# A change to a kernel

A Trainium2 kernel in Tile. Each change is traced through the code before it is run; then its result is given, and at the end why.

## The inputs

From the reference program:

~~~python
D_MODEL = 2048
BATCH = 1
SEQ = 256
DEPTH = 1
N_MEM = 256
HG_HEADS = 16
HG_KDIM = 128
HG_VDIM = 128
D_HG = HG_HEADS * HG_KDIM
D_HG_V = HG_HEADS * HG_VDIM
M2_HEADS = 32
M2_HEADDIM = 64
D_M2 = M2_HEADS * M2_HEADDIM
M2_GROUPS = 8
M2_DSTATE = 128
M2_CONV = 4
D_XBC = D_M2 + 2 * M2_GROUPS * M2_DSTATE
CHUNK = 64
XA_HEADS = 4
XA_HEADDIM = D_MODEL // XA_HEADS
D_FF = 5632
FFN_CONV = 3
NORM_EPS = 1e-6
M2_NORM_EPS = 1e-5
LB_FLOOR = 1e-30
IN_SPLITS = (D_HG, D_HG, D_HG_V, D_HG_V, D_M2, D_XBC, M2_HEADS, D_MODEL, D_MODEL)
N_IN = D_HG + D_HG + D_HG_V + D_HG_V + D_M2 + D_XBC + M2_HEADS + D_MODEL + D_MODEL
kernel_name = "hybrid_hgrn2_mamba2_gated_xattn_convglu"
_drawn_inputs = setup_inputs
def setup_inputs(seed: int = 0) -> dict:
    key = jax.random.key(seed)
    ks = jax.random.split(key, 32)
    L = DEPTH
    f32 = jnp.float32
    def nrm(k, shape, scale):
        return jax.random.normal(k, shape, f32) * scale
    dt0 = jnp.exp(jax.random.uniform(ks[8], (L, M2_HEADS), f32) * (math.log(0.1) - math.log(0.001))
                  + math.log(0.001))
    return {
        "x": nrm(ks[0], (BATCH, SEQ, D_MODEL), 1.0),
        "mem": nrm(ks[1], (BATCH, N_MEM, D_MODEL), 1.0),
        "mix_norm_g": 1.0 + nrm(ks[2], (L, D_MODEL), 0.02),
        "w_in": nrm(ks[3], (L, D_MODEL, N_IN), D_MODEL ** -0.5),
        "hg_lb_logits": 1.0 + nrm(ks[4], (L, D_HG), 0.3),
        "hg_norm_g": 1.0 + nrm(ks[5], (L, D_HG_V), 0.02),
        "m2_conv_w": nrm(ks[6], (L, M2_CONV, D_XBC), M2_CONV ** -0.5),
        "m2_conv_b": nrm(ks[7], (L, D_XBC), 0.02),
        "m2_dt_bias": dt0 + jnp.log(-jnp.expm1(-dt0)),
        "m2_A_log": jnp.log(jax.random.uniform(ks[9], (L, M2_HEADS), f32, 1.0, 16.0)),
        "m2_D": 1.0 + nrm(ks[10], (L, M2_HEADS), 0.1),
        "m2_norm_g": 1.0 + nrm(ks[11], (L, D_M2), 0.02),
        "w_branch_hg": nrm(ks[12], (L, D_HG_V, D_MODEL), D_HG_V ** -0.5),
        "w_branch_m2": nrm(ks[13], (L, D_M2, D_MODEL), D_M2 ** -0.5),
        "w_out": nrm(ks[14], (L, D_MODEL, D_MODEL), D_MODEL ** -0.5),
        "mem_norm_g": 1.0 + nrm(ks[15], (D_MODEL,), 0.02),
        "xa_norm_g": 1.0 + nrm(ks[16], (L, D_MODEL), 0.02),
        "xa_wq": nrm(ks[17], (L, D_MODEL, D_MODEL), D_MODEL ** -0.5),
        "xa_wkv": nrm(ks[18], (L, D_MODEL, 2 * D_MODEL), D_MODEL ** -0.5),
        "xa_wo": nrm(ks[19], (L, D_MODEL, D_MODEL), D_MODEL ** -0.5),
        "ffn_norm_g": 1.0 + nrm(ks[20], (L, D_MODEL), 0.02),
        "ffn_w_up": nrm(ks[21], (L, D_MODEL, 2 * D_FF), D_MODEL ** -0.5),
        "ffn_conv_w": nrm(ks[22], (L, FFN_CONV, D_FF), FFN_CONV ** -0.5),
        "ffn_conv_b": nrm(ks[23], (L, D_FF), 0.02),
        "ffn_w_down": nrm(ks[24], (L, D_FF, D_MODEL), D_FF ** -0.5),
        "final_norm_g": 1.0 + nrm(ks[25], (D_MODEL,), 0.02),
    }
def setup_inputs(seed=0):
    import zlib
    import numpy as np
    out = dict(_drawn_inputs(seed))
    spreads = {}
    factors = {'hg_norm_g': 5.746,
     'm2_conv_b': 4.096,
     'm2_norm_g': 6.069,
     'mem_norm_g': 8.0,
     'xa_norm_g': 8.0,
     'ffn_norm_g': 4.325,
     'ffn_conv_b': 6.233,
     'final_norm_g': 2.725}
    for name, (base, spread) in spreads.items():
        noise = np.random.default_rng([zlib.crc32(name.encode()), seed]).standard_normal(out[name].shape)
        drawn = base * np.exp(spread * noise) if base else spread * noise
        out[name] = __import__('jax').numpy.asarray(drawn.astype(out[name].dtype))
    for name, factor in factors.items():
        out[name] = (out[name] * factor).astype(out[name].dtype)
    return out
~~~

## The kernel

This version passes the check below.

~~~python
from contextlib import ExitStack
import numpy as np
import concourse.bass as bass
import concourse.tile as tile
from concourse import mybir
from concourse._compat import with_exitstack
F32 = mybir.dt.float32
F32R = mybir.dt.float32r
I32 = mybir.dt.int32
U8 = mybir.dt.uint8
AF = mybir.ActivationFunctionType
ALU = mybir.AluOpType
AX = mybir.AxisListType
PSUM = bass.MemoryType.PSUM
DRAM = bass.MemoryType.DRAM
P = 128
T = 256
D = 2048
KD = D // P
FF = 5632
KF = FF // P
FP = 4
FPK = KF // FP
HEADS = 16
GROUPS = 8
EPS = 1e-6
M2_EPS = 1e-5
LN2 = 0.6931471805599453
LEVELS = (1, 2, 4, 8, 16, 32, 64)
PCOLS = {}
_off = 0
for _n, _w in (("mem_g", KD), ("mix_g", KD), ("xa_g", KD), ("ffn_g", KD), ("fin_g", KD),
               ("hg_g", KD), ("m2_g", KD), ("lb", KD), ("m2_cw", 128), ("m2_cb", 32),
               ("m2_d", KD), ("f_cw", KF * 3), ("f_cb", KF), ("dtb", 1), ("alog", 1)):
    PCOLS[_n] = (_off, _w)
    _off += _w
NPAR = _off
SMALL = 5
B = 32
MASKW = SMALL * B
CONSTW = P + T + P + B
@with_exitstack
def hybrid_trunk(ctx, tc, xT, memT, par, cst, msk, w_ka, w_va, w_hg, w_hv, w_ghg, w_bhg, w_dt,
                 w_m2, w_gm2, w_bm2, w_out, w_q, w_o, w_up, w_dn, outT):
    nc = tc.nc
    V, S, G, PE = nc.vector, nc.scalar, nc.gpsimd, nc.tensor
    cp = ctx.enter_context(tc.tile_pool(name="cp", bufs=1))
    dp = ctx.enter_context(tc.tile_pool(name="dp", bufs=1, space=DRAM))
    big = ctx.enter_context(tc.tile_pool(name="big", bufs=1))
    wp = ctx.enter_context(tc.tile_pool(name="wp", bufs=3))
    pj = ctx.enter_context(tc.tile_pool(name="pj", bufs=4, space=PSUM))
    pl = ctx.enter_context(tc.tile_pool(name="pl", bufs=2, space=PSUM))
    pm_ = ctx.enter_context(tc.tile_pool(name="pmisc", bufs=2, space=PSUM))
    nc.scalar.preload_act_table_set("natural_log_exp_and_others")
    order = [w_ka[n] for n in range(KD)]
    for h in range(HEADS):
        if h % 4 == 0:
            order += [w_hv[h // 4, i] for i in range(4)]
        order += [w_hg[h, i] for i in range(3)]
    order += [w_dt[0]] + [w_m2[0, i] for i in range(6)]
    for n in range(KD):
        order += [w_ghg[n], w_bhg[n]]
    for g in range(1, GROUPS):
        order += [w_m2[g, i] for i in range(6)]
    NF = 3
    order += [w_gm2[n] for n in range(NF)]
    for n in range(KD):
        if n + NF < KD:
            order.append(w_gm2[n + NF])
        order.append(w_bm2[n])
    order += [w_out[n] for n in range(KD)]
    order += [w_q[n] for n in range(KD)]
    order += [w_va[g, i] for g in range(4) for i in range(4)]
    order += [w_o[n] for n in range(KD)]
    order += [w_up[c, i] for c in range(KF) for i in range(2)]
    order += [w_dn[n, i] for n in range(KD) for i in range(FP)]
    AHEAD = 2
    WB = 5
    ready = []
    state = {"issued": 0, "used": 0}
    def halves(w, c, d):
        raw, cols, parts = w
        half = (cols // 256) * 128
        a, b = (0, half) if c < half else (half, cols)
        if c == a:
            hi = wp.tile([P, 1024], F32R, name="hi", bufs=WB)
            lo = wp.tile([P, 1024], F32R, name="lo", bufs=WB)
            parts.append((a, b, hi, lo))
        _, _, hi, lo = parts[-1]
        S.copy(out=hi[:, c - a:d - a], in_=raw[:, c:d])
        V.tensor_tensor(out=lo[:, c - a:d - a], in0=raw[:, c:d],
                        in1=hi[:, c - a:d - a].bitcast(F32), op=ALU.subtract)
    def fetch(pool=wp, name="raw", bufs=3):
        src = order[state["issued"]]
        state["issued"] += 1
        w = (pool.tile([P, 2048], F32, name=name, bufs=bufs), src.shape[1], [])
        return src, w
    def issue():
        src, w = fetch()
        cols = w[1]
        nc.sync.dma_start(out=w[0][:, 0:cols], in_=src)
        half = (cols // 256) * 128
        halves(w, 0, half)
        halves(w, half, cols)
        ready.append(w[2])
    background = []
    def step():
        for gen in list(background):
            if next(gen, False) is False:
                background.remove(gen)
    def drain():
        while background:
            step()
    def prefetch(ahead):
        while state["issued"] < min(state["used"] + ahead, len(order)):
            issue()
    def weights():
        step()
        prefetch(1 + AHEAD)
        state["used"] += 1
        return viewer(ready.pop(0))
    def viewer(parts):
        def view(j, width):
            for a, b, hi, lo in parts:
                if a <= j * width < b:
                    o = j * width - a
                    return hi[:, o:o + width], lo[:, o:o + width]
        return view
    def mm_pair(ps, w, j, hl, first, last):
        wh, wl = w(j, P)
        if last:
            PE.matmul(ps[:, 0:T], lhsT=wl, rhs=hl[:, 0:T], start=False, stop=False)
            PE.matmul(ps, lhsT=wh, rhs=hl, start=first, stop=True)
        else:
            PE.matmul(ps, lhsT=wh, rhs=hl, start=first, stop=False)
            PE.matmul(ps[:, 0:T], lhsT=wl, rhs=hl[:, 0:T], start=False, stop=False)
    def mm_three(ps, w, j, hl, first, last):
        wh, wl = w(j, P)
        PE.matmul(ps[:, 0:T], lhsT=wh, rhs=hl[:, 0:T], start=first, stop=False)
        PE.matmul(ps[:, 0:T], lhsT=wh, rhs=hl[:, T:2 * T], start=False, stop=False)
        PE.matmul(ps[:, 0:T], lhsT=wl, rhs=hl[:, 0:T], start=False, stop=last)
    def project(hl):
        w = weights()
        ps = pj.tile([P, 512], F32, name="proj")
        for k in range(KD):
            mm_pair(ps, w, k, hl[:, k, :], k == 0, k == KD - 1)
        return ps
    def project_tok(hl):
        ps = [pj.tile([P, 512], F32, name="proj") for _ in range(2)]
        for i in range(4):
            w = weights()
            for j in range(4):
                k = 4 * i + j
                wh, wl = w(j, 512)
                for g in range(2):
                    x1 = hl[:, k, g * P:(g + 1) * P]
                    x2 = hl[:, k, T + g * P:T + (g + 1) * P]
                    PE.matmul(ps[g], lhsT=x1, rhs=wh, start=(k == 0), stop=False)
                    PE.matmul(ps[g], lhsT=x1, rhs=wl, start=False, stop=False)
                    PE.matmul(ps[g], lhsT=x2, rhs=wh, start=False, stop=(k == KD - 1))
        return ps
    def join(pool, ps, out):
        tmp = pool.tile([P, T], F32, name="jt", bufs=2)
        S.copy(out=tmp, in_=ps[:, T:2 * T])
        V.tensor_tensor(out=out, in0=ps[:, 0:T], in1=tmp, op=ALU.add)
    def join_add(pool, ps, res, out):
        tmp = pool.tile([P, T], F32, name="jt", bufs=2)
        V.tensor_tensor(out=out, in0=ps[:, 0:T], in1=res, op=ALU.add)
        S.copy(out=tmp, in_=ps[:, T:2 * T])
        V.tensor_tensor(out=out, in0=out, in1=tmp, op=ALU.add)
    def split_scaled(dst, src, g):
        S.activation(out=dst[:, 0:T], in_=src, func=AF.Copy, scale=g)
        V.scalar_tensor_tensor(out=dst[:, T:2 * T], in0=src, scalar=g, in1=dst[:, 0:T].bitcast(F32),
                               op0=ALU.mult, op1=ALU.subtract)
    def split(dst, src):
        S.copy(out=dst[:, 0:T], in_=src)
        V.tensor_tensor(out=dst[:, T:2 * T], in0=src, in1=dst[:, 0:T].bitcast(F32), op=ALU.subtract)
    def rsqrt(out, ps, scale, eps_t):
        S.activation(out=out, in_=ps, func=AF.Ln, bias=eps_t, scale=scale)
        S.activation(out=out, in_=out, func=AF.Exp, scale=-0.5)
    def sumsq(pool, acc, src, first):
        if first:
            S.activation(out=acc, in_=src, func=AF.Square)
        else:
            sq = pool.tile([P, T], F32, name="sq", bufs=2)
            S.activation(out=sq, in_=src, func=AF.Square)
            V.tensor_tensor(out=acc, in0=acc, in1=sq, op=ALU.add)
    def row_rsqrt(pool, out, acc):
        ps = pm_.tile([P, 512], F32, name="misc")
        PE.matmul(ps[:, 0:T], lhsT=ones, rhs=acc, start=True, stop=True)
        rsqrt(out, ps[:, 0:T], 1.0 / D, eps_t)
    def col_rsqrt(out, acc):
        ps = pm_.tile([P, 512], F32, name="misc")
        for g in range(2):
            PE.matmul(ps[:, g:g + 1], lhsT=acc[:, g * P:(g + 1) * P], rhs=ones[:, 0:1],
                      start=True, stop=True)
        rsqrt(out, ps[:, 0:2], 1.0 / D, eps_t)
    s1 = big.tile([P, KD, 512], F32R, name="s1")
    s2 = big.tile([P, KD, 512], F32R, name="s2")
    par_t = cp.tile([P, NPAR], F32, name="par_t")
    cst_t = cp.tile([P, CONSTW], F32, name="cst_t")
    msk_t = cp.tile([P, MASKW], U8, name="msk_t")
    ones = cp.tile([P, P], F32, name="ones")
    eps_t = cp.tile([P, 1], F32, name="eps_t")
    eps2_t = cp.tile([P, 1], F32, name="eps2_t")
    G.memset(ones, 1.0)
    G.memset(eps_t, EPS)
    G.memset(eps2_t, M2_EPS)
    def pc(name, i=0, n=1):
        o, _ = PCOLS[name]
        return par_t[:, o + i:o + i + n]
    eye = cst_t[:, 0:P]
    smask = cst_t[:, P:P + T]
    tri = cst_t[:, P + T:P + T + P]
    eyeb = cst_t[:, P + T + P:CONSTW]
    kT_d = dp.tile([P, KD, T], F32, name="kT_d")
    h2_d = dp.tile([P, KD, T], F32, name="h2_d")
    cum_d = dp.tile([32, T], F32, name="cum_d")
    r_mc = cp.tile([P, 2], F32, name="r_mc")
    with tc.tile_pool(name="st", bufs=1) as st:
        mraw = st.tile([P, KD, T], F32, name="mraw")
        xraw = big.tile([P, KD, T], F32, name="h")
        mski = st.tile([P, MASKW], I32, name="mski")
        macc = st.tile([P, T], F32, name="macc")
        xacc = st.tile([P, T], F32, name="xacc")
        r_mb = st.tile([P, T], F32, name="r_mb")
        r_xb = st.tile([P, T], F32, name="r_xb")
        nc.sync.dma_start(out=par_t[:, 0:8 * KD], in_=par[:, 0:8 * KD])
        first = [fetch(st, "raw0", 3) for _ in range(3)]
        pss = [pj.tile([P, 512], F32, name="proj") for _ in first]
        for k0, k1 in ((0, 2), (2, 4), (4, 8), (8, 12), (12, 16)):
            nc.sync.dma_start(out=mraw[:, k0:k1, :], in_=memT[:, k0:k1, :])
            for src, w in first:
                nc.sync.dma_start(out=w[0][:, P * k0:P * k1], in_=src[:, P * k0:P * k1])
            for k in range(k0, k1):
                split_scaled(s1[:, k, :], mraw[:, k, :], pc("mem_g", k))
            for (_, w), ps in zip(first, pss):
                halves(w, P * k0, P * k1)
                for k in range(k0, k1):
                    mm_pair(ps, viewer(w[2]), k, s1[:, k, :], k == 0, k == KD - 1)
            for k in range(k0, k1):
                sumsq(st, macc, mraw[:, k, :], k == 0)
        state["used"] = len(first)
        prefetch(AHEAD)
        for n in range(KD):
            ps = pss[n] if n < len(pss) else project(s1)
            if n == 0:
                row_rsqrt(st, r_mb, macc)
                col_rsqrt(r_mc, macc)
            if 3 <= n < 7:
                k = 4 * n - 12
                nc.sync.dma_start(out=xraw[:, k:k + 4, :], in_=xT[:, k:k + 4, :])
            if n == 7:
                nc.sync.dma_start(out=par_t[:, 8 * KD:NPAR], in_=par[:, 8 * KD:NPAR])
                nc.sync.dma_start(out=cst_t, in_=cst)
                nc.sync.dma_start(out=mski, in_=msk)
            if 4 <= n < 8:
                for k in range(4 * n - 16, 4 * n - 12):
                    sumsq(st, xacc, xraw[:, k, :], k == 0)
            if n == 7:
                row_rsqrt(st, r_xb, xacc)
            if 7 <= n < 15:
                for k in (2 * n - 14, 2 * n - 13):
                    u = st.tile([P, T], F32, name="u", bufs=2)
                    V.scalar_tensor_tensor(out=u, in0=xraw[:, k, :], scalar=pc("mix_g", k),
                                           in1=r_xb, op0=ALU.mult, op1=ALU.mult)
                    split(s2[:, k, :], u)
            kt = st.tile([P, T], F32, name="kt", bufs=2)
            join(st, ps, kt)
            V.tensor_tensor(out=kt, in0=kt, in1=r_mb, op=ALU.mult)
            nc.sync.dma_start(out=kT_d[:, n, :], in_=kt)
        V.tensor_copy(out=msk_t, in_=mski)
        lb = st.tile([P, 4, KD], F32, name="lb")
        V.tensor_tensor(out=lb[:, 0], in0=pc("lb", 0, KD), in1=pc("lb", 0, KD), op=ALU.subtract)
        S.activation(out=lb[:, 0], in_=lb[:, 0], func=AF.Exp)
        V.reciprocal(out=lb[:, 1], in_=lb[:, 0])
        V.tensor_tensor(out=lb[:, 0], in0=lb[:, 0], in1=lb[:, 1], op=ALU.mult)
        V.tensor_tensor(out=lb[:, 1], in0=lb[:, 0], in1=lb[:, 0], op=ALU.subtract)
        qsc = cp.tile([P, KD], F32, name="qsc")
        V.tensor_scalar(out=qsc, in0=lb[:, 1], scalar1=-(P ** -0.5), scalar2=P ** -0.5,
                        op0=ALU.mult, op1=ALU.add)
        V.tensor_scalar(out=lb[:, 2], in0=lb[:, 1], scalar1=1e-30, scalar2=2.0 ** 60,
                        op0=ALU.max, op1=ALU.mult)
        S.activation(out=lb[:, 3], in_=lb[:, 2], func=AF.Ln)
        lnl = cp.tile([P, KD], F32, name="lnl")
        nlnl = cp.tile([P, KD], F32, name="nlnl")
        V.tensor_scalar(out=lnl, in0=lb[:, 3], scalar1=-60.0 * LN2, scalar2=None, op0=ALU.add)
        V.tensor_scalar(out=nlnl, in0=lnl, scalar1=-1.0, scalar2=None, op0=ALU.mult)
    pm = big.tile([P, KD, T], F32, name="h")
    mx = ctx.enter_context(ExitStack())
    mp = mx.enter_context(tc.tile_pool(name="mp", bufs=1))
    ab = [mp.tile([P, 3 * P], F32, name=f"a{i}") for i in range(2)]
    for a in ab:
        G.memset(a, 0.0)
    def softplus_neg_abs(x, w, absolute=False):
        if not absolute:
            S.activation(out=w, in_=x, func=AF.Abs)
            x = w
        S.activation(out=w, in_=x, func=AF.Exp, scale=-1.0)
        S.activation(out=w, in_=w, func=AF.Ln, bias=1.0)
    def free(t, off, dims):
        return bass.AP(t.tensor, t.offset + off, [list(t.ap[0])] + [list(d) for d in dims])
    vtok = {}
    def hg_project(h):
        if h % 4 == 0:
            ps = project_tok(s2)
            v = mp.tile([P, 2, 512], F32, name="vc", bufs=2)
            for g in range(2):
                S.copy(out=v[:, g, :], in_=ps[g])
            vtok["v"] = v
        v = vtok["v"]
        kq = mp.tile([P, 2, T], F32, name="kq", bufs=2)
        zz = mp.tile([P, 2, T], F32, name="sz", bufs=2)
        ps = project(s2)
        tmp = mp.tile([P, T], F32, name="jt", bufs=2)
        S.activation(out=tmp, in_=ps[:, T:2 * T], func=AF.Copy, scale=qsc[:, h:h + 1])
        V.scalar_tensor_tensor(out=kq[:, 1, :], in0=ps[:, 0:T], scalar=qsc[:, h:h + 1], in1=tmp,
                               op0=ALU.mult, op1=ALU.add)
        ps = project(s2)
        join(mp, ps, zz[:, 0, :])
        ps = project(s2)
        join(mp, ps, zz[:, 1, :])
        return kq, zz, v
    def hg_scan(h, kq, zz, v):
        hv = (h % 4) * P
        w = mp.tile([P, 3, T], F32, name="w", bufs=1)
        S.activation(out=w[:, 0:2, :], in_=zz, func=AF.Abs)
        S.activation(out=w[:, 2, :], in_=zz[:, 0, :], func=AF.Abs, bias=nlnl[:, h:h + 1])
        softplus_neg_abs(w, w, absolute=True)
        lf = mp.tile([P, T], F32, name="lf", bufs=1)
        V.tensor_scalar(out=lf, in0=zz[:, 0, :], scalar1=lnl[:, h:h + 1], scalar2=0.0,
                        op0=ALU.max, op1=ALU.min)
        V.tensor_tensor(out=lf, in0=lf, in1=w[:, 0, :], op=ALU.subtract)
        V.tensor_tensor(out=lf, in0=lf, in1=w[:, 2, :], op=ALU.add)
        bb = mp.tile([P, 2, T], F32, name="bb", bufs=1)
        V.tensor_tensor_scan(out=bb[:, 1, :], data0=smask, data1=lf, initial=0.0,
                             op0=ALU.mult, op1=ALU.add)
        S.mul(out=bb[:, 0, :], in_=bb[:, 1, :], mul=-1.0)
        t = mp.tile([P, T], F32, name="t", bufs=1)
        V.scalar_tensor_tensor(out=t, in0=zz[:, 0, :], scalar=0.0, in1=w[:, 0, :],
                               op0=ALU.max, op1=ALU.add)
        S.activation(out=kq[:, 0, :], in_=t, func=AF.Exp, scale=-1.0)
        so = mp.tile([P, T], F32, name="so", bufs=2)
        V.scalar_tensor_tensor(out=so, in0=zz[:, 1, :], scalar=0.0, in1=w[:, 1, :],
                               op0=ALU.min, op1=ALU.subtract)
        S.activation(out=so, in_=so, func=AF.Exp)
        l1 = mp.tile([P, P], F32, name="l1", bufs=1)
        S.activation(out=l1, in_=lf[:, 1:T:2], func=AF.Exp)
        e = [mp.tile([P, 3, T], F32, name=f"e{j}", bufs=1) for j in range(2)]
        lev = {hw: e[i // 3][:, i % 3, :] for i, hw in enumerate(LEVELS[1:])}
        for j in range(2):
            for hw in LEVELS[1 + 3 * j:4 + 3 * j]:
                nb = T // (2 * hw)
                V.tensor_tensor(out=lev[hw].rearrange("p (n c i) -> p n c i", c=2, i=hw),
                                in0=free(bb, 0, [(2 * hw, nb), (T + hw, 2), (1, hw)]),
                                in1=free(bb, hw - 1, [(2 * hw, nb), (T, 2), (0, hw)]),
                                op=ALU.subtract)
            S.activation(out=e[j], in_=e[j], func=AF.Exp)
        ec = mp.tile([P, T], F32, name="ec", bufs=1)
        S.activation(out=ec[:, 0:P], in_=bb[:, 0, 0:P], func=AF.Exp, bias=bb[:, 1, P - 1:P])
        S.activation(out=ec[:, P:T], in_=bb[:, 1, P:T], func=AF.Exp)
        yield True
        V.tensor_tensor(out=l1, in0=l1, in1=kq[:, 1, 1:T:2], op=ALU.mult)
        for hw in LEVELS[1:]:
            nb = T // (2 * hw)
            ev = lev[hw].rearrange("p (n c i) -> p n c i", c=2, i=hw)
            V.tensor_tensor(out=ev, in0=ev, in1=free(kq, 0, [(2 * hw, nb), (T + hw, 2), (1, hw)]),
                            op=ALU.mult)
        ecv = ec.rearrange("p (c i) -> p c i", c=2)
        V.tensor_tensor(out=ecv, in0=ecv, in1=free(kq, 0, [(T + P, 2), (1, P)]), op=ALU.mult)
        yield True
        a = ab[h % 2]
        lp = pl.tile([P, 512], F32, name="lev")
        for blk in range(P // B):
            rows = slice(blk * B, (blk + 1) * B)
            for g in range(2):
                t0 = g * P + blk * B
                k_ = kq[:, 0, t0:t0 + B]
                PE.matmul(lp[rows, g * B:(g + 1) * B], lhsT=k_, rhs=kq[:, 1, t0:t0 + B],
                          start=True, stop=True)
                PE.matmul(lp[rows, 2 * B + g * B // 2:2 * B + (g + 1) * B // 2], lhsT=k_,
                          rhs=l1[:, t0 // 2:(t0 + B) // 2], start=True, stop=True)
                for i, hw in enumerate(LEVELS[1:SMALL]):
                    o = 3 * B + (2 * i + g) * B
                    PE.matmul(lp[rows, o:o + B], lhsT=lev[hw][:, t0:t0 + B],
                              rhs=lev[hw][:, t0:t0 + B], start=True, stop=True)
        sm = mp.tile([P, 2, B], F32, name="sm", bufs=1)
        V.tensor_tensor(out=sm, in0=lp[:, 0:2 * B].rearrange("p (g t) -> p g t", g=2),
                        in1=free(eyeb, 0, [(0, 2), (1, B)]), op=ALU.mult)
        V.copy_predicated(out=sm[:, :, 1:B:2], mask=free(msk_t, 1, [(0, 2), (2, B // 2)]),
                          data=lp[:, 2 * B:3 * B].rearrange("p (g t) -> p g t", g=2))
        for i in range(1, SMALL):
            o = B + 2 * i * B
            V.copy_predicated(out=sm, mask=free(msk_t, i * B, [(0, 2), (1, B)]),
                              data=lp[:, o:o + 2 * B].rearrange("p (g t) -> p g t", g=2))
        yield True
        ps = pm_.tile([P, 512], F32, name="misc")
        for g in range(2):
            for s0 in (0, 2 * B):
                t0 = g * P + s0
                PE.matmul(ps[s0:s0 + B, g * B:(g + 1) * B], lhsT=lev[32][:, t0:t0 + B],
                          rhs=lev[32][:, t0 + B:t0 + 2 * B], start=True, stop=True)
            t0 = g * P
            PE.matmul(ps[0:2 * B, P + 2 * g * B:P + 2 * (g + 1) * B],
                      lhsT=lev[64][:, t0:t0 + 2 * B], rhs=lev[64][:, t0 + 2 * B:t0 + 4 * B],
                      start=True, stop=True)
        PE.matmul(ps[:, T:3 * P], lhsT=ec[:, 0:P], rhs=ec[:, P:T], start=True, stop=True)
        for blk in range(P // B):
            rows = slice(blk * B, (blk + 1) * B)
            V.tensor_copy(out=free(a[rows, :], blk * B, [(2 * P, 2), (1, B)]), in_=sm[rows])
        for s0 in (0, 2 * B):
            rows = slice(s0, s0 + B)
            V.tensor_copy(out=free(a[rows, :], s0 + B, [(2 * P, 2), (1, B)]),
                          in_=ps[rows, 0:2 * B].rearrange("p (g t) -> p g t", g=2))
        V.tensor_copy(out=free(a[0:2 * B, :], 2 * B, [(2 * P, 2), (1, 2 * B)]),
                      in_=ps[0:2 * B, P:T].rearrange("p (g t) -> p g t", g=2))
        S.copy(out=a[:, P:2 * P], in_=ps[:, T:3 * P])
        yield True
        ps = pm_.tile([P, 512], F32, name="misc")
        PE.matmul(ps[:, 0:T], lhsT=v[:, 0, hv:hv + P], rhs=a[:, 0:T], start=True, stop=False)
        PE.matmul(ps[:, P:T], lhsT=v[:, 1, hv:hv + P], rhs=a[:, T:3 * P], start=False, stop=True)
        V.tensor_tensor(out=so, in0=ps[:, 0:T], in1=so, op=ALU.mult)
        sq = mp.tile([P, T], F32, name="sq", bufs=2)
        S.activation(out=sq, in_=so, func=AF.Square)
        yield True
        ps = pm_.tile([P, 512], F32, name="misc")
        PE.matmul(ps[:, 0:T], lhsT=ones, rhs=sq, start=True, stop=True)
        r = mp.tile([P, T], F32, name="r", bufs=1)
        rsqrt(r, ps[:, 0:T], 1.0 / P, eps_t)
        V.scalar_tensor_tensor(out=so, in0=so, scalar=pc("hg_g", h), in1=r,
                               op0=ALU.mult, op1=ALU.mult)
        split(yh[:, h, :], so)
    yh = big.tile([P, KD, 512], F32R, name="s1")
    for h in range(HEADS):
        background.append(hg_scan(h, *hg_project(h)))
    dt_tok = cp.tile([P, 2, 32], F32, name="dt_tok")
    cum_tok = cp.tile([P, 2, 32], F32, name="cum_tok")
    def m2_dt():
        ps = project(s2)
        raw = mp.tile([P, T], F32, name="t", bufs=1)
        join(mp, ps, raw)
        V.tensor_scalar(out=raw[0:32], in0=raw[0:32], scalar1=pc("dtb")[0:32], scalar2=None,
                        op0=ALU.add)
        w = mp.tile([P, T], F32, name="lf", bufs=1)
        softplus_neg_abs(raw[0:32], w[0:32])
        V.scalar_tensor_tensor(out=raw[0:32], in0=raw[0:32], scalar=0.0, in1=w[0:32],
                               op0=ALU.max, op1=ALU.add)
        an = mp.tile([P, 1], F32, name="sq", bufs=2)
        S.activation(out=an[0:32], in_=pc("alog")[0:32], func=AF.Exp)
        V.tensor_scalar(out=w[0:32], in0=raw[0:32], scalar1=an[0:32], scalar2=-1.0,
                        op0=ALU.mult, op1=ALU.mult)
        one = mp.tile([P, T], F32, name="ec", bufs=1)
        V.memset(one[0:32], 1.0)
        cum = mp.tile([P, T], F32, name="so", bufs=2)
        V.tensor_tensor_scan(out=cum[0:32], data0=one[0:32], data1=w[0:32], initial=0.0,
                             op0=ALU.mult, op1=ALU.add)
        nc.sync.dma_start(out=cum_d, in_=cum[0:32])
        ps = pm_.tile([P, 512], F32, name="misc")
        for g in range(2):
            PE.transpose(ps[:, 32 * g:32 * g + 32], raw[0:32, g * P:(g + 1) * P], eye[0:32, 0:32])
            PE.transpose(ps[:, 64 + 32 * g:96 + 32 * g], cum[0:32, g * P:(g + 1) * P],
                         eye[0:32, 0:32])
        V.tensor_copy(out=dt_tok, in_=ps[:, 0:64].rearrange("p (g h) -> p g h", g=2))
        V.tensor_copy(out=cum_tok, in_=ps[:, 64:128].rearrange("p (g h) -> p g h", g=2))
    def m2_chunk(g, i):
        return 2 * g + i if i < 2 else (16 + g if i == 2 else 24 + g)
    def m2_project(g):
        sz = mp.tile([P, 6, T], F32, name="sz", bufs=2)
        cb = mp.tile([P, 4, T], F32, name="vc", bufs=2)
        nc.sync.dma_start(out=cb, in_=cum_d[4 * g:4 * g + 4, :].partition_broadcast(P))
        for i in range(4):
            c = m2_chunk(g, i)
            ps = project(s2)
            raw = mp.tile([P, T], F32, name="t", bufs=1)
            join(mp, ps, raw)
            o = sz[:, i, :]
            S.activation(out=o, in_=raw, func=AF.Identity, bias=pc("m2_cb", c),
                         scale=pc("m2_cw", 4 * c + 3))
            for s in range(1, 4):
                V.scalar_tensor_tensor(out=o[:, s:T], in0=raw[:, 0:T - s],
                                       scalar=pc("m2_cw", 4 * c + 3 - s), in1=o[:, s:T],
                                       op0=ALU.mult, op1=ALU.add)
        silu(sz[:, 0:4, :], 4)
        for i in range(4, 6):
            ps = project(s2)
            join(mp, ps, sz[:, i, :])
        return sz, cb
    def silu(x, n):
        w = mp.tile([P, 4, T], F32, name="w", bufs=1)[:, 0:n, :]
        softplus_neg_abs(x, w)
        V.scalar_tensor_tensor(out=w, in0=x, scalar=0.0, in1=w, op0=ALU.min, op1=ALU.subtract)
        S.activation(out=w, in_=w, func=AF.Exp)
        V.tensor_tensor(out=x, in0=x, in1=w, op=ALU.mult)
    def m2_scan(g, sz, cb):
        silu(sz[:, 4:6, :], 2)
        lm = [mp.tile([P, 2, 3 * P], F32, name=f"e{j}", bufs=1) for j in range(2)]
        for j in range(4):
            hd = 4 * g + j
            l = lm[j // 2][:, j % 2, :]
            V.tensor_scalar(out=l[:, 0:T], in0=cb[:, j, :], scalar1=cum_tok[:, 0, hd:hd + 1],
                            scalar2=0.0, op0=ALU.subtract, op1=ALU.min)
            V.tensor_scalar(out=l[:, T:3 * P], in0=cb[:, j, P:T],
                            scalar1=cum_tok[:, 1, hd:hd + 1], scalar2=0.0,
                            op0=ALU.subtract, op1=ALU.min)
        for j in range(2):
            S.activation(out=lm[j], in_=lm[j], func=AF.Exp)
        yield True
        yield True
        bm, cm = sz[:, 2, :], sz[:, 3, :]
        ps = pm_.tile([P, 512], F32, name="misc")
        PE.matmul(ps[:, 0:T], lhsT=bm[:, 0:P], rhs=cm, start=True, stop=True)
        PE.matmul(ps[:, T:3 * P], lhsT=bm[:, P:T], rhs=cm[:, P:T], start=True, stop=True)
        cbm = ab[g % 2]
        own = [(2 * P, 2), (1, P)]
        V.tensor_tensor(out=free(cbm, 0, own), in0=free(ps, 0, own),
                        in1=free(tri, 0, [(0, 2), (1, P)]), op=ALU.mult)
        S.copy(out=cbm[:, P:T], in_=ps[:, P:T])
        for j in range(2):
            V.tensor_tensor(out=lm[j], in0=lm[j], in1=free(cbm, 0, [(0, 2), (1, 3 * P)]),
                            op=ALU.mult)
        tp = pl.tile([P, 512], F32, name="lev")
        for q in range(2):
            for i in range(2):
                PE.transpose(tp[:, q * T + i * P:q * T + (i + 1) * P],
                             sz[:, i, q * P:(q + 1) * P], eye)
        xd = mp.tile([P, 2, T], F32, name="bb", bufs=1)
        V.tensor_tensor(out=xd.rearrange("p q (h c) -> p q h c", c=64),
                        in0=tp.rearrange("p (q h c) -> p q h c", q=2, c=64),
                        in1=free(dt_tok, 4 * g, [(32, 2), (1, 4), (0, 64)]), op=ALU.mult)
        yield True
        yp = pm_.tile([P, 512], F32, name="misc")
        for j in range(4):
            rows = slice(64 * (j % 2), 64 * (j % 2) + 64)
            o = (j // 2) * T
            PE.matmul(yp[rows, o:o + T], lhsT=xd[:, 0, 64 * j:64 * j + 64], rhs=lm[j // 2][:, j % 2, 0:T],
                      start=True, stop=False)
            PE.matmul(yp[rows, o + P:o + T], lhsT=xd[:, 1, 64 * j:64 * j + 64],
                      rhs=lm[j // 2][:, j % 2, T:3 * P], start=False, stop=True)
        y = mp.tile([P, 2, T], F32, name="kq", bufs=2)
        for i in range(2):
            V.scalar_tensor_tensor(out=y[:, i, :], in0=sz[:, i, :], scalar=pc("m2_d", 2 * g + i),
                                   in1=yp[:, i * T:(i + 1) * T], op0=ALU.mult, op1=ALU.add)
        V.tensor_tensor(out=y, in0=y, in1=sz[:, 4:6, :], op=ALU.mult)
        sq = mp.tile([P, 2, T], F32, name="bb", bufs=1)
        S.activation(out=sq, in_=y, func=AF.Square)
        V.tensor_tensor(out=sq[:, 0, :], in0=sq[:, 0, :], in1=sq[:, 1, :], op=ALU.add)
        yield True
        ps = pm_.tile([P, 512], F32, name="misc")
        PE.matmul(ps[:, 0:T], lhsT=ones, rhs=sq[:, 0, :], start=True, stop=True)
        r = mp.tile([P, T], F32, name="r", bufs=1)
        rsqrt(r, ps[:, 0:T], 1.0 / T, eps2_t)
        for i in range(2):
            V.scalar_tensor_tensor(out=y[:, i, :], in0=y[:, i, :], scalar=pc("m2_g", 2 * g + i),
                                   in1=r, op0=ALU.mult, op1=ALU.mult)
            split(ym[:, 2 * g + i, :], y[:, i, :])
    def gate(pool_tag, bufs):
        ps = project(s2)
        z = mp.tile([P, T], F32, name="r", bufs=1)
        join(mp, ps, z)
        s = mp.tile([P, T], F32, name=pool_tag, bufs=bufs)
        softplus_neg_abs(z, s)
        V.scalar_tensor_tensor(out=s, in0=z, scalar=0.0, in1=s, op0=ALU.min, op1=ALU.subtract)
        S.activation(out=s, in_=s, func=AF.Exp)
        return s
    m2_dt()
    scan = m2_scan(0, *m2_project(0))
    for n in range(KD):
        sg = gate("gs", NF + 1)
        if n == KD - 2:
            background.append(scan)
        ps = project(yh)
        t = mp.tile([P, T], F32, name="t", bufs=1)
        join(mp, ps, t)
        V.tensor_tensor(out=pm[:, n, :], in0=t, in1=sg, op=ALU.mult)
    ym = big.tile([P, KD, 512], F32R, name="s1")
    for g in range(1, GROUPS):
        background.append(m2_scan(g, *m2_project(g)))
    sgs = [gate("gs", NF + 1) for n in range(NF)]
    for n in range(KD):
        if n + NF < KD:
            sgs.append(gate("gs", NF + 1))
        ps = project(ym)
        t = mp.tile([P, T], F32, name="t", bufs=1)
        join(mp, ps, t)
        V.tensor_tensor(out=t, in0=t, in1=sgs[n], op=ALU.mult)
        V.tensor_tensor(out=pm[:, n, :], in0=pm[:, n, :], in1=t, op=ALU.add)
    mg = big.tile([P, KD, 512], F32R, name="s2")
    for n in range(KD):
        split(mg[:, n, :], pm[:, n, :])
    drain()
    mx.close()
    xp = ctx.enter_context(ExitStack())
    ap = xp.enter_context(tc.tile_pool(name="ap", bufs=1))
    h1 = big.tile([P, KD, T], F32, name="h")
    u2 = big.tile([P, KD, 512], F32R, name="s1")
    acc = ap.tile([P, T], F32, name="acc", bufs=2)
    kT = ap.tile([P, KD, T], F32, name="kT")
    nc.sync.dma_start(out=kT, in_=kT_d)
    for n in range(KD):
        if n % 2 == 0:
            xr = ap.tile([P, 2, T], F32, name="xr", bufs=2)
            nc.sync.dma_start(out=xr, in_=xT[:, n:n + 2, :])
        ps = project(mg)
        join_add(ap, ps, xr[:, n % 2, :], h1[:, n, :])
        split_scaled(u2[:, n, :], h1[:, n, :], pc("xa_g", n))
        sumsq(ap, acc, h1[:, n, :], n == 0)
    r_qc = ap.tile([P, 2], F32, name="r_qc")
    col_rsqrt(r_qc, acc)
    qs_c = ap.tile([P, 2], F32, name="qs_c")
    V.tensor_scalar(out=qs_c, in0=r_qc, scalar1=512.0 ** -0.5, scalar2=None, op0=ALU.mult)
    m2s = big.tile([P, KD, 512], F32R, name="s2")
    pTs = []
    def attend(h, qT):
        yield True
        prs = []
        for g in range(2):
            ps = pm_.tile([P, 512], F32, name="misc")
            for c in range(4):
                PE.matmul(ps[:, 0:T], lhsT=qT[:, c, g * P:(g + 1) * P], rhs=kT[:, 4 * h + c, :],
                          start=(c == 0), stop=(c == 3))
            mxv = ap.tile([P, 4], F32, name="mxv", bufs=2)
            V.tensor_reduce(out=mxv[:, 0:1], in_=ps[:, 0:T], axis=AX.X, op=ALU.max)
            V.tensor_scalar(out=mxv[:, 1:2], in0=mxv[:, 0:1], scalar1=qs_c[:, g:g + 1],
                            scalar2=-1.0, op0=ALU.mult, op1=ALU.mult)
            pr = ap.tile([P, T], F32, name="pr", bufs=2)
            S.activation(out=pr, in_=ps[:, 0:T], func=AF.Exp, bias=mxv[:, 1:2],
                         scale=qs_c[:, g:g + 1], accum_out=mxv[:, 2:3])
            V.reciprocal(out=mxv[:, 3:4], in_=mxv[:, 2:3])
            V.tensor_scalar(out=pr, in0=pr, scalar1=mxv[:, 3:4], scalar2=None, op0=ALU.mult)
            prs.append(pr)
        yield True
        pT = ap.tile([P, 2, T], F32, name="pT", bufs=4)
        for g in range(2):
            tp = pl.tile([P, 512], F32, name="lev")
            for m in range(2):
                PE.transpose(tp[:, m * P:(m + 1) * P], prs[g][:, m * P:(m + 1) * P], eye)
            S.copy(out=pT[:, :, g * P:(g + 1) * P], in_=tp[:, 0:T].rearrange("p (m t) -> p m t", m=2))
        pTs.append(pT)
    def weigh(h, v):
        for c in range(4):
            ps = pm_.tile([P, 512], F32, name="misc")
            for m in range(2):
                PE.matmul(ps[:, 0:T], lhsT=v[:, m, c * P:(c + 1) * P], rhs=pTs[h][:, m, :],
                          start=(m == 0), stop=(m == 1))
            o = ap.tile([P, T], F32, name="o", bufs=2)
            V.tensor_copy(out=o, in_=ps[:, 0:T])
            split(oh[:, 4 * h + c, :], o)
            if c == 1:
                yield True
    for h in range(4):
        qT = ap.tile([P, 4, T], F32, name="qT", bufs=2)
        for c in range(4):
            k = 4 * h + c
            if c % 2 == 0:
                mr = ap.tile([P, 2, T], F32, name="xr", bufs=2)
                nc.sync.dma_start(out=mr, in_=memT[:, k:k + 2, :])
            ps = project(u2)
            join(ap, ps, qT[:, c, :])
            split_scaled(m2s[:, k, :], mr[:, c % 2, :], pc("mem_g", k))
        background.append(attend(h, qT))
    oh = big.tile([P, KD, 512], F32R, name="s1")
    for h in range(4):
        ps = project_tok(m2s)
        v = ap.tile([P, 2, 512], F32, name="va", bufs=2)
        for g in range(2):
            S.activation(out=v[:, g, :], in_=ps[g], func=AF.Copy, scale=r_mc[:, g:g + 1])
        background.append(weigh(h, v))
    drain()
    u3 = big.tile([P, KD, 512], F32R, name="s2")
    acc = ap.tile([P, T], F32, name="acc", bufs=2)
    for n in range(KD):
        ps = project(oh)
        join_add(ap, ps, h1[:, n, :], h1[:, n, :])
        nc.sync.dma_start(out=h2_d[:, n, :], in_=h1[:, n, :])
        split_scaled(u3[:, n, :], h1[:, n, :], pc("ffn_g", n))
        sumsq(ap, acc, h1[:, n, :], n == 0)
    r_f = cp.tile([P, T], F32, name="r_f")
    row_rsqrt(ap, r_f, acc)
    xp.close()
    fp = ctx.enter_context(tc.tile_pool(name="fp", bufs=1))
    ha = fp.tile([P, KF - 24, 512], F32R, name="ha")
    hb = big.tile([P, 8, 512], F32R, name="h")
    hc = big.tile([P, KD, 512], F32R, name="s1")
    hid = [ha[:, i, :] for i in range(KF - 24)] + [hc[:, i, :] for i in range(KD)] \
        + [hb[:, i, :] for i in range(8)]
    for c in range(KF):
        ps = project(u3)
        g = fp.tile([P, T], F32, name="g", bufs=1)
        join(fp, ps, g)
        V.tensor_tensor(out=g, in0=g, in1=r_f, op=ALU.mult)
        gc = fp.tile([P, T], F32, name="gc", bufs=2)
        S.activation(out=gc, in_=g, func=AF.Identity, bias=pc("f_cb", c), scale=pc("f_cw", 3 * c + 2))
        for s in range(1, 3):
            V.scalar_tensor_tensor(out=gc[:, s:T], in0=g[:, 0:T - s],
                                   scalar=pc("f_cw", 3 * c + 2 - s), in1=gc[:, s:T],
                                   op0=ALU.mult, op1=ALU.add)
        S.activation(out=gc, in_=gc, func=AF.Gelu)
        V.tensor_tensor(out=gc, in0=gc, in1=r_f, op=ALU.mult)
        ps = project(u3)
        up = fp.tile([P, T], F32, name="up", bufs=1)
        join(fp, ps, up)
        V.tensor_tensor(out=gc, in0=gc, in1=up, op=ALU.mult)
        split(hid[c], gc)
    h3 = big.tile([P, KD, T], F32, name="s2")
    acc = fp.tile([P, T], F32, name="acc")
    for n in range(KD):
        last = n == KD - 1
        hr = fp.tile([P, T], F32, name="hr", bufs=2)
        nc.sync.dma_start(out=hr, in_=h2_d[:, n, :])
        ps = pj.tile([P, 512], F32, name="proj")
        for i in range(FP):
            w = weights()
            for j in range(FPK):
                k = i * FPK + j
                if last:
                    mm_three(ps, w, j, hid[k], k == 0, k == KF - 1)
                else:
                    mm_pair(ps, w, j, hid[k], k == 0, k == KF - 1)
        t = fp.tile([P, T], F32, name="gc", bufs=2)
        if last:
            V.tensor_tensor(out=t, in0=ps[:, 0:T], in1=hr, op=ALU.add)
        else:
            join_add(fp, ps, hr, t)
        if n == 1:
            with tc.tile_critical():
                nc.scalar.preload_act_table_set("natural_log_exp_and_others")
                sq = fp.tile([P, T], F32, name="sq", bufs=2)
                S.activation(out=sq, in_=t, func=AF.Square)
            V.tensor_tensor(out=acc, in0=acc, in1=sq, op=ALU.add)
        elif not last:
            sumsq(fp, acc, t, n == 0)
        else:
            sq = fp.tile([P, T], F32, name="sq", bufs=2)
            S.activation(out=sq, in_=t, func=AF.Square)
        V.tensor_scalar(out=h3[:, n, :], in0=t, scalar1=pc("fin_g", n), scalar2=None, op0=ALU.mult)
    ps = pm_.tile([P, 512], F32, name="misc")
    PE.matmul(ps[:, 0:T], lhsT=ones, rhs=acc, start=True, stop=False)
    PE.matmul(ps[:, 0:T], lhsT=ones, rhs=sq, start=False, stop=True)
    rsqrt(r_f, ps[:, 0:T], 1.0 / D, eps_t)
    n = 0
    for i, m in enumerate((1, 1, 2, 2, 2, 2, 2, 2, 2)):
        V.tensor_tensor(out=h3[:, n:n + m, :], in0=h3[:, n:n + m, :],
                        in1=free(r_f, 0, [(0, m), (1, T)]), op=ALU.mult)
        (nc.sync, nc.scalar)[i % 2].dma_start(out=outT[:, n:n + m, :], in_=h3[:, n:n + m, :])
        n += m
def _cols(w):
    k, n = w.shape
    return np.ascontiguousarray(
        w.reshape(k // P, P, n // P, P).transpose(2, 1, 0, 3)).reshape(n // P, P, k)
def _toks(w):
    k, n = w.shape
    return np.ascontiguousarray(
        w.reshape(4, k // (4 * P), P, n // 512, 512).transpose(3, 0, 2, 1, 4)
    ).reshape(n // 512, 4, P, 2048)
def _vec(v):
    return np.asarray(v).reshape(-1, P).T
def _tokens(x):
    return np.ascontiguousarray(np.asarray(x).reshape(T, KD, P).transpose(2, 1, 0))
def _layout(inp):
    f = np.float32
    w_in = inp["w_in"][0]
    cut = lambda a, n: w_in[:, a:a + n]
    hg = np.stack([_cols(cut(0, 2048)), _cols(cut(2048, 2048)), _cols(cut(6144, 2048))], 1)
    z = _cols(cut(8192, 2048)).reshape(GROUPS, 2, P, 2048)
    xs = _cols(cut(10240, 2048)).reshape(GROUPS, 2, P, 2048)
    b = _cols(cut(12288, 1024))[:, None]
    c = _cols(cut(13312, 1024))[:, None]
    dt = np.zeros((D, P), f)
    dt[:, :32] = cut(14336, 32)
    wkv = inp["xa_wkv"][0]
    up = _cols(inp["ffn_w_up"][0])
    dn = inp["ffn_w_down"][0].reshape(FP, FPK, P, KD, P).transpose(3, 0, 2, 1, 4)
    par = np.zeros((P, NPAR), f)
    def put(name, a):
        o, w = PCOLS[name]
        par[:a.shape[0], o:o + w] = a
    put("mix_g", _vec(inp["mix_norm_g"][0]))
    put("mem_g", _vec(inp["mem_norm_g"]))
    put("xa_g", _vec(inp["xa_norm_g"][0]))
    put("ffn_g", _vec(inp["ffn_norm_g"][0]))
    put("fin_g", _vec(inp["final_norm_g"]))
    put("hg_g", _vec(inp["hg_norm_g"][0]))
    put("m2_g", _vec(inp["m2_norm_g"][0]))
    put("lb", _vec(inp["hg_lb_logits"][0]))
    put("m2_cw", inp["m2_conv_w"][0].T.reshape(32, P, 4).transpose(1, 0, 2).reshape(P, 128))
    put("m2_cb", _vec(inp["m2_conv_b"][0]))
    put("m2_d", _vec(np.repeat(inp["m2_D"][0], 64)))
    put("f_cw", inp["ffn_conv_w"][0].T.reshape(KF, P, 3).transpose(1, 0, 2).reshape(P, KF * 3))
    put("f_cb", _vec(inp["ffn_conv_b"][0]))
    put("dtb", inp["m2_dt_bias"][0].reshape(32, 1))
    put("alog", inp["m2_A_log"][0].reshape(32, 1))
    i = np.arange(P)
    cst = np.zeros((P, CONSTW), f)
    cst[:, 0:P] = np.eye(P, dtype=f)
    cst[:, P:P + T] = 1.0
    cst[:, P + P] = 0.0
    tri = (i[:, None] <= i[None, :]).astype(f)
    cst[:, P + T:P + T + P] = tri
    cst[:, P + T + P:] = np.tile(np.eye(B, dtype=f), (P // B, 1))
    s, t = (i % B)[:, None], np.arange(B)[None, :]
    msk = np.concatenate([(s // (2 * w) == t // (2 * w)) & (s % (2 * w) < w) & (t % (2 * w) >= w)
                          for w in LEVELS[:SMALL]], 1).astype(np.int32)
    return {
        "xT": _tokens(inp["x"]), "memT": _tokens(inp["mem"]), "par": par, "cst": cst, "msk": msk,
        "w_ka": _cols(wkv[:, :D]), "w_va": _toks(wkv[:, D:]),
        "w_hg": hg, "w_hv": _toks(cut(4096, 2048)), "w_ghg": _cols(cut(14368, 2048)),
        "w_bhg": _cols(inp["w_branch_hg"][0]), "w_dt": _cols(dt),
        "w_m2": np.concatenate([xs, b, c, z], 1), "w_gm2": _cols(cut(16416, 2048)),
        "w_bm2": _cols(inp["w_branch_m2"][0]), "w_out": _cols(inp["w_out"][0]),
        "w_q": _cols(inp["xa_wq"][0]), "w_o": _cols(inp["xa_wo"][0]),
        "w_up": np.stack([up[:KF], up[KF:]], 1),
        "w_dn": np.ascontiguousarray(dn).reshape(KD, FP, P, FPK * P),
    }
def kernel(**inputs):
    import concourse.bacc as _bacc
    from concourse.bass_utils import run_bass_kernel_spmd as _run
    arrays = _layout({k: np.asarray(v) for k, v in inputs.items()})
    nc = _bacc.Bacc("TRN2", target_bir_lowering=False, num_devices=1)
    args, feed = [], {}
    for name, a in arrays.items():
        feed[f"in_{name}"] = np.ascontiguousarray(a)
        args.append(nc.dram_tensor(f"in_{name}", a.shape, mybir.dt.from_np(a.dtype),
                                   kind="ExternalInput").ap())
    out = nc.dram_tensor("outT", (P, KD, T), F32, kind="ExternalOutput").ap()
    with tile.TileContext(nc) as tc:
        hybrid_trunk(tc, *args, out)
    r = _run(nc, [feed], core_ids=[0])
    return np.asarray(r.results[0]["outT"]).transpose(2, 1, 0).reshape(1, T, D)
~~~

## The check

Each version is built for the chip and then run in the instruction-level simulator with its race detector on. The run must end, and the outputs must be finite and agree with the reference within bounds. A version can fail by a data race, a semaphore race, a deadlock, NaN or inf, wrong values, a read of memory that it has not written, or a refusal by the build. The simulator fills memory that was never written with NaN and refuses most reads of bytes that still belong to an earlier tile. Tile gives a tile its slot at its first write; tiles of one tag take their slots in the order in which the code first writes them, while other ready work may be reordered; a deadlock over slots is found when the kernel is built.

## Change 1, to the kernel above

~~~diff
--- before.py
+++ after.py
@@ -434,7 +434,7 @@
     for h in range(HEADS):
         background.append(hg_scan(h, *hg_project(h)))
     dt_tok = cp.tile([P, 2, 32], F32, name="dt_tok")
-    cum_tok = cp.tile([P, 2, 32], F32, name="cum_tok")
+    ncum_tok = cp.tile([P, 2, 32], F32, name="ncum_tok")
     def m2_dt():
         ps = project(s2)
         raw = mp.tile([P, T], F32, name="t", bufs=1)
@@ -461,7 +461,8 @@
             PE.transpose(ps[:, 64 + 32 * g:96 + 32 * g], cum[0:32, g * P:(g + 1) * P],
                          eye[0:32, 0:32])
         V.tensor_copy(out=dt_tok, in_=ps[:, 0:64].rearrange("p (g h) -> p g h", g=2))
-        V.tensor_copy(out=cum_tok, in_=ps[:, 64:128].rearrange("p (g h) -> p g h", g=2))
+        V.tensor_scalar(out=ncum_tok, in0=ps[:, 64:128].rearrange("p (g h) -> p g h", g=2),
+                        scalar1=-1.0, scalar2=None, op0=ALU.mult)
     def m2_chunk(g, i):
         return 2 * g + i if i < 2 else (16 + g if i == 2 else 24 + g)
     def m2_project(g):
@@ -497,13 +498,9 @@
         for j in range(4):
             hd = 4 * g + j
             l = lm[j // 2][:, j % 2, :]
-            V.tensor_scalar(out=l[:, 0:T], in0=cb[:, j, :], scalar1=cum_tok[:, 0, hd:hd + 1],
-                            scalar2=0.0, op0=ALU.subtract, op1=ALU.min)
-            V.tensor_scalar(out=l[:, T:3 * P], in0=cb[:, j, P:T],
-                            scalar1=cum_tok[:, 1, hd:hd + 1], scalar2=0.0,
-                            op0=ALU.subtract, op1=ALU.min)
-        for j in range(2):
-            S.activation(out=lm[j], in_=lm[j], func=AF.Exp)
+            S.activation(out=l[:, 0:T], in_=cb[:, j, :], func=AF.Exp, bias=ncum_tok[:, 0, hd:hd + 1])
+            S.activation(out=l[:, T:3 * P], in_=cb[:, j, P:T], func=AF.Exp,
+                         bias=ncum_tok[:, 1, hd:hd + 1])
         yield True
         yield True
         bm, cm = sz[:, 2, :], sz[:, 3, :]
@@ -516,8 +513,9 @@
                         in1=free(tri, 0, [(0, 2), (1, P)]), op=ALU.mult)
         S.copy(out=cbm[:, P:T], in_=ps[:, P:T])
         for j in range(2):
-            V.tensor_tensor(out=lm[j], in0=lm[j], in1=free(cbm, 0, [(0, 2), (1, 3 * P)]),
-                            op=ALU.mult)
+            V.scalar_tensor_tensor(out=lm[j], in0=lm[j], scalar=1.0,
+                                   in1=free(cbm, 0, [(0, 2), (1, 3 * P)]),
+                                   op0=ALU.min, op1=ALU.mult)
         tp = pl.tile([P, 512], F32, name="lev")
         for q in range(2):
             for i in range(2):
~~~

### Trace

1. The hunks in order.
- Hunk 1: `cum_tok` is renamed `ncum_tok`, same pool `cp`, same shape [128, 2, 32] fp32.
- Hunk 2: in `m2_dt` the VectorE copy from `ps[:, 64:128]` (tag "misc", PSUM) becomes a `tensor_scalar` multiply by -1.0 into `ncum_tok`.
- Hunk 3: in `m2_scan` eight VectorE subtract/min ops and two in-place Exps go. Eight ScalarE Exps replace them, reading `cb` (tag "vc") with a bias column of `ncum_tok` and writing `lm` (tags "e0", "e1").
- Hunk 4: `lm[j] * cbm` becomes `min(lm[j], 1.0) * cbm` as a `scalar_tensor_tensor`. The clamp now sits after the Exp.

2. The name. `cum_tok` had one writer (hunk 2) and two reading lines (hunk 3), all changed. `m2_dt()` is called before `m2_scan(0, ...)` is created, and it writes all 64 columns of `ncum_tok` on 128 partitions. The tile size is unchanged, so space is unchanged.

3. Hunk 2. The transposes write `ps[:, 64 + 32 * g:96 + 32 * g]` for g = 0, 1, which is columns 64..127, exactly the range read. VectorE reads one PSUM tensor with an immediate scalar and writes fp32 SBUF, which is legal. Its neighbour, the `dt_tok` copy, reads the same bank from the same engine. Result: `ncum_tok[p, q, hd] = -cum[hd, 128q + p]`.

4. Hunk 3, operands and coverage. `l = lm[j // 2][:, j % 2, :]` has 384 columns.
- For j = 0: `lm[0][:, 0, 0:256]` from `cb[:, 0, :]` (256 wide), and `lm[0][:, 0, 256:384]` from `cb[:, 0, 128:256]` (128 wide).
- j = 1 fills `lm[0][:, 1]`, and j = 3 fills `lm[1][:, 1]`. Both tiles are written in full before hunk 4 reads them.
- `hd` runs 0..3 at g = 0, 16..19 at g = 4 and 28..31 at g = 7, all inside 32.
- The bias is a [128, 1] fp32 SBUF pointer, which the Trainium skill, "ScalarE: Activation LUTs", allows, applied as scale·in + bias before the lookup.
- Exp belongs to the preloaded "natural_log_exp_and_others" set, also used by the neighbouring `silu(sz[:, 4:6, :], 2)`.

5. Does the change of first writer disturb slots? The first write of "e0"/"e1" (`bufs=1`) moves from VectorE to ScalarE, and the last reader of `cb` moves likewise. The earlier "e" tile is last read by the previous scan's `yp` matmuls, or for g = 0 by the `lev` matmuls of the last `hg_scan`. Those are traced earlier, since the generators yield at the same points as before, and none depends on the new Exps. `cb` for g + 2 needs the slot of `cb` for g, freed by Exps traced before that DMA. The removed ops carried no hand-written waits; Tile derives the new edges from `cb` (DMA), `ncum_tok` (VectorE) and `lm`. Every one of these waits points to an earlier traced instruction, so likely no cycle forms.

6. The exponent. `cb[p, j, t] = cum[hd, t]` on all partitions, so the Exp argument at partition s, column t is `cum[hd, t] - cum[hd, s]` in the first block and `cum[hd, t] - cum[hd, 128 + s]`, t in 128..255, in the second. In `m2_dt`, `w = raw * an * -1.0` with `raw` a softplus (positive) and `an = exp(alog)` in 1..16. `cum` is the running sum over all 256 tokens (`data0=one`), so it falls monotonically. For t ≥ s the argument is ≤ 0. For t < s it is positive, the sum of dt·A over tokens t+1..s, up to 127 terms at s = 127, t = 0. The old `op1=ALU.min` with `scalar2=0.0` cut this to 0 before the Exp. Can the unclamped argument overflow fp32?

7. The numbers. fp32 ends at 3.4e38, so exp overflows past ln(3.4e38) ≈ 88.7. Over 127 terms the mean dt·A must exceed 88.7 / 127 ≈ 0.70.
- The projection `raw` is a normalised token (gain about 1; `mix_norm_g` has no extra factor) times `w_in` columns of scale 2048^-0.5, so it is about N(0, 1).
- The bias is the inverse softplus of dt0 in 0.001..0.1, roughly ln(dt0).
- While small, softplus(b + z) ≈ dt0·e^z, with mean dt0·1.65. At dt0 = 0.1 (b ≈ -2.25) saturation trims the mean to about 0.15.
- Head with dt0 = 0.1, A = 8: 0.15 · 8 · 127 ≈ 152, overflow. Head with dt0 = 0.04, A = 12: 0.062 · 12 · 127 ≈ 94, overflow. Head with dt0 = 0.01, A = 16: 0.0165 · 16 · 127 ≈ 34, finite.
- The condition is roughly dt0·A > 0.45. With ln(dt0) uniform over a span of 4.6, the share per head is ln(A / 4.5) / 4.6 for A > 4.5. The integral of ln(A / 4.5) over 4.5..16 is 16 · 1.27 - 11.5 ≈ 8.8, and 8.8 / 15 / 4.6 ≈ 0.13.
- The chance that none of 32 heads qualifies is 0.87^32 ≈ 0.012.

So `lm` almost surely receives inf at high s, low t, straight from the new Exp.

8. Hunk 4: does the inf survive? `op0=ALU.min` with 1.0 runs first, so min(inf, 1) = 1, and only then the product with `cbm`. In the columns where t < s, `cbm` is `ps * tri` with `tri[s, t] = (s <= t)`, which is 0 there, on `own = [(2 * P, 2), (1, P)]` (columns 0..127 and 256..383). The product is 1 · 0 = 0, with no inf · 0. Columns 128..255 of the first block have t > s, an argument ≤ 0. Since min(exp(x), 1) = exp(min(x, 0)), the values after this line equal the old ones. The operands are two SBUF fp32 tensors from partition 0 and an immediate, written in place over `in0`; the zero-step dimension of `in1` is a free dimension. The shape is 2 × 384 on both sides.

9. What counts as failure? The arithmetic downstream of hunk 4 is unchanged, so an output comparison alone would agree. But the inf is written to SBUF by the ScalarE Exp and read by VectorE as `in0` in a later instruction. It stands in `lm` between the two, across two yields, and an inf on the way is a listed failure. The Trainium skill does not say how the simulator treats a non-finite intermediate. The printed lines show only that it exists.

10. Weighing. Names, shapes, coverage, engine legality, slots and ordering close in steps 2 to 5, and wrong values close in step 8. The remaining fault depends on the data, not the schedule: the unclamped `S.activation(out=l[:, 0:T], ..., func=AF.Exp, bias=ncum_tok[...])` overflows for the first head with mean dt·A above 0.70, about 99 % likely among 32 heads. A pass needs the run to tolerate that inf until `op0=ALU.min` removes it. The forecast is a failure by inf in `lm`, in the first `m2_scan` group that holds such a head.

Verdict before the run: it produces NaN or inf (chance of passing: 33 in 100).

### Result

The version produced NaN or inf.

~~~text
NonfiniteError: dt.float32@vc_8035_set+640:[[1024, 128], [1, 128]]_acted has 2 nonfinite elements, 0.01220703125%
~~~

## Trying a fix

Step 7 found it. In `vc_8035_set+640`, 640 = 2 * 256 + 128 is `cb[:, 2, P:T]`: the second new Exp, at j = 2. Two of its 128 * 128 results (0.0122%) overflow, necessarily at t < s. The group is not named.

~~~diff
--- before.py
+++ after.py
@@ -499,7 +499,9 @@
             hd = 4 * g + j
             l = lm[j // 2][:, j % 2, :]
-            S.activation(out=l[:, 0:T], in_=cb[:, j, :], func=AF.Exp, bias=ncum_tok[:, 0, hd:hd + 1])
-            S.activation(out=l[:, T:3 * P], in_=cb[:, j, P:T], func=AF.Exp,
+            S.activation(out=l[:, 0:T], in_=cb[:, j, :], func=AF.Abs, bias=ncum_tok[:, 0, hd:hd + 1])
+            S.activation(out=l[:, T:3 * P], in_=cb[:, j, P:T], func=AF.Abs,
                          bias=ncum_tok[:, 1, hd:hd + 1])
+        for j in range(2):
+            S.activation(out=lm[j], in_=lm[j], func=AF.Exp, scale=-1.0)
         yield True
         yield True
~~~

Both Abs calls keep the subtraction on ScalarE. The Exp of the negated magnitude lies in 0..1 everywhere. For t >= s it equals the old value; for t < s it is finite and `tri` zeroes it. Abs with a bias column already runs in `hg_scan`. Two in-place Exps return, each reading 2 * 384 fully written columns; no tile is added. The remaining risk is a second fault hidden behind the overflow, which seems small. Chance of passing: 93 in 100.

The patched version passed the check.

The run confirms that no activation overflows on these inputs and that the outputs agree; the patched version was not run on a chip. The patch cures the fault. It gives up the direct Exp: eight Abs calls and two in-place Exps stand in for eight Exps. `op0=ALU.min` has nothing left to clip, so a plain product would do there. A clamp before the Exp on VectorE would also mend it, but puts work back on VectorE that the change had taken off.

## Why change 1 failed

In the simulator an activation's result must be finite when it is produced: the run stopped at the Exp itself, so the later `op0=ALU.min` could not help. The rule comes from the message. Before the change, `op1=ALU.min` with 0.0 stood in front of the Exp. By the code, min with 1.0 precedes the multiply by the `tri`-masked `cbm`, so likely only the checker objects; not run on a chip.

The trace in hindsight. The forecast was right, by the right cause. Steps 6 and 7 decided it and hold; step 7's shares rest on estimated means of dt. Step 10 quoted the first-block Exp, while the message points to the second-block Exp, which step 6 also covered. Step 9 left open whether a non-finite intermediate is tolerated; the message settles that the run stops at the activation. Step 8's claim of equal values after a real overflow was not run: the failing version stopped before that line, and the patched version produces no inf.

To carry over. When a clamp moves from before an Exp to after it, bound the unclamped argument over the masked-out entries too, against about 88.7 for fp32. The simulator rejects an inf at the activation that produces it, even if a later min would remove it.
